# A change to a kernel

A Trainium2 kernel in raw Bass. Each change is traced through the code before it is run; then its result is given, and at the end why.

## The inputs

From the reference program:

~~~python
D_MODEL = 1024
BATCH = 1
SEQ = 512
DEPTH = 2
DEC_BATCH = 8
DEC_SEQ = 8
PAST_LEN = 2048
PAGE_SIZE = 128
N_EVEN = (DEPTH + 1) // 2
N_ODD = DEPTH // 2
HEAD_DIM = 64
H_DIFF = D_MODEL // 256
DV_DIFF = 2 * HEAD_DIM
H_DIL = D_MODEL // 128
ROT_DIM = HEAD_DIM // 4
ROPE_THETA = 500000.0
DIL_PATTERNS = ((128, 1), (512, 4), (2048, 16))
WIN_MAX = 2048
CONV_K = 31
D_CONV = D_MODEL
N_GROUPS = 4
E_PER_GROUP = 8
N_EXPERTS = N_GROUPS * E_PER_GROUP
TOP_K_INNER = 2
D_EXPERT = D_MODEL // 2
Q_BLOCK = 128
MOE_BLOCK = 128
EPS = 1e-6
NEG = -1e30
D_QK_DIFF = H_DIFF * HEAD_DIM
D_V_DIFF = H_DIFF * DV_DIFF
D_DIL = H_DIL * HEAD_DIM
D_PROJ = 4 * D_QK_DIFF + D_V_DIFF + 3 * D_DIL
D_MIX = D_V_DIFF + D_DIL
kernel_name = "hybrid_diffattn_dilated_conformer_hmoe_step"
~~~

The reference program's inputs, by name, type and shape:

~~~text
x_prompt: float32 [1, 512, 1024]
x_sample: float32 [8, 8, 1024]
cache_k_diff: float32 [1, 160, 128, 4, 128]
cache_v_diff: float32 [1, 160, 128, 4, 128]
cache_win_k: float32 [1, 8, 2048, 8, 64]
cache_win_v: float32 [1, 8, 2048, 8, 64]
state_conv: float32 [1, 8, 30, 1024]
page_table: int32 [8, 16]
norm_mix: float32 [2, 1024]
norm_ffn: float32 [2, 1024]
norm_final: float32 [1024]
w_in_attn: float32 [1, 1024, 3072]
lambda_q1: float32 [1, 64]
lambda_k1: float32 [1, 64]
lambda_q2: float32 [1, 64]
lambda_k2: float32 [1, 64]
subln_gain: float32 [1, 128]
w_out_attn: float32 [1, 1024, 1024]
w_pw1: float32 [1, 1024, 2048]
b_pw1: float32 [1, 2048]
w_dw: float32 [1, 31, 1024]
b_dw: float32 [1, 1024]
ln_conv_gain: float32 [1, 1024]
ln_conv_bias: float32 [1, 1024]
w_pw2: float32 [1, 1024, 1024]
b_pw2: float32 [1, 1024]
w_router_group: float32 [2, 1024, 4]
w_router_expert: float32 [2, 4, 1024, 8]
w_exp_gate: float32 [2, 32, 1024, 512]
w_exp_up: float32 [2, 32, 1024, 512]
w_exp_down: float32 [2, 32, 512, 1024]
~~~

## The kernel

This version passes the check below. Parts that the changes do not touch are left out, as marked.

~~~python
import math
from contextlib import ExitStack
import numpy as np
import concourse.bass as bass
from concourse import mybir
P = 128
D = 1024
KC = D // P
TP, TS = 512, 64
T = TP + TS
NT = 5
NB, NQ = 8, 8
PAST, PAGE = 2048, 128
NPG = PAST // PAGE
# ... lines 15 to 20 left out
PATTERNS = ((128, 1), (512, 4), (2048, 16))
NE, F = 32, 512
HB = 64
NX = 20
NPB, NXP = NE // 2, NX // 2
# ... lines 26 to 32 stand in the diff
def log_count(dist):
    dist = np.asarray(dist)
    n = sum(((dist >= 0) & (dist % d == 0) & (dist <= w)).astype(np.float32) for w, d in PATTERNS)
    return np.where(n > 0, np.log(np.maximum(n, 1)), NEG).astype(np.float32)
def constants():
    f = np.float32
    c = {}
    r, k = np.arange(P)[:, None], np.arange(P)[None, :]
    c["ident"] = np.eye(P, dtype=f)
    c["ones"] = np.ones((P, P), f)
    c["before"] = (r < k).astype(f)
    c["causal"] = np.where(k <= r, 0, NEG).astype(f)
    c["dilated"] = np.concatenate([log_count(P * d + r - k) for d in (3, 2, 1, 0)], 1)
    q = r % 8
    kk = np.arange(120)[None, :]
    off = kk - 56
    inside = (off >= 0) & (off < 8)
    c["new_diff"] = np.where(inside & (off <= q), 0, NEG).astype(f)
    c["new_win"] = np.where(inside, log_count(np.where(inside, q - off, 0)), NEG).astype(f)
    j = np.arange(NWIN)
    pos = np.where(j < 768, 16 * (j // 8) + j % 8, 1536 + j - 768)
    c["old_win"] = log_count(PAST + q - pos[None, :])
    pair = np.zeros((P, 32), f)
# ... lines 56 to 60 left out
    inv = (f(500000.0) ** (-np.arange(8, dtype=f) / f(8))).astype(f)
    rope = np.zeros((P, NT, 2, 8), f)
    for t in range(NT):
        p = (t * P + np.arange(P)) if t < 4 else PAST + np.arange(P) % 8
        ang = (p.astype(f)[:, None] * inv[None, :]).astype(f)
        rope[:, t, 0], rope[:, t, 1] = np.cos(ang), np.sin(ang)
    c["rope"] = rope.reshape(P, -1)
    sub = (np.arange(P) % 32) // 8
# ... lines 69 to 88 stand in the diff
          ("b_pw1", 16), ("router", 2 * KC * 36), ("lambdas", 4)]
def build(nc, x_prompt, x_sample, ck, cv, wk, wv, st_rows, st_cols, ptab, w_in, w_out, w_pw1, w_pw2,
          w_g, w_u, w_d, params, consts, vecs,
          y_p, y_s, nkd_p, nvd_p, nkd_s, nvd_s, nwk_p, nwv_p, nwk_s, nwv_s, ncv_p, ncv_s):
    f32, i32 = mybir.dt.float32, mybir.dt.int32
    ALU, ACT, AX = mybir.AluOpType, mybir.ActivationFunctionType, mybir.AxisListType
    ctx = ExitStack()
    def sb(name, shape, dt=f32):
        return ctx.enter_context(nc.sbuf_tensor(name, shape, dt))
    def sem(name):
        return ctx.enter_context(nc.semaphore(name))
    def scratch(name, shape):
# ... lines 101 to 107 stand in the diff
    big = sb("big", [P, 14848])
    cst_np = constants()
    ccol, o = {}, 0
    for name, a in cst_np.items():
        ccol[name] = (o, a.shape[1])
# ... lines 113 to 120 left out
    sti = sb("sti", [P, NB * NPG], i32)
    xgain = sb("xgain", [P, 2, KC])
    pt_sb = sti[0:1, :]
    def C(name):
        a, w = ccol[name]
        return cst[:, a:a + w]
    def PR(name):
        a, w = pcol[name]
        return par[:, a:a + w]
    xt = x[:, :].rearrange("p (t d) -> p t d", t=NT)
    ident, ones = C("ident"), C("ones")
# ... lines 132 to 138 stand in the diff
            v = v.rearrange("p (a b) -> p a b", a=shape[0])
        elif len(shape) == 3:
            v = v.rearrange("p (a b c) -> p a b c", a=shape[0], b=shape[1])
        return v
    def X(a, n, *shape):
# ... lines 144 to 149 left out
    qT = [B(0, 2048, 4, 512), B(6144, 2048, 4, 512)]
    kT = [B(2048, 2048, 4, 512), B(8192, 2048, 4, 512)]
    vP = [B(4096, 2048, 4, 512), B(10240, 2048, 4, 512)]
    qS = [B(12288, 576, 9, 4, 16), B(12800, 576, 9, 4, 16)]
    kS = [B(13312, 256, 4, 64), B(13568, 256, 4, 64)]
    vS = [B(13824, 512), B(14336, 512)]
    zrow = X(0, 2048, 4, 512)
    PTsb = X(0, 2048, 2, 2, 512)
    Ex = X(2048, 2048, 2, 2, 512)
    orow = X(4096, 256, 2, 128)
    orow4 = X(4352, 512, 4, 128)
    rtmp = X(4352, 256, 4, 8, 8)
    S_d, S_w = B(0, 2112), B(2112, 1344)
    KTs = B(3456, 4096, 8, 512)
    PT_d, PT_w = B(7552, 2176, 17, 128), B(9728, 1408, 11, 128)
    aux = X(0, 2048, 4, 512)
    O_all = [X(2048, 1024, 8, 128), X(3072, 1024, 8, 128)]
    Qcur = X(4096, 256, 2, 4, 32)
    comb, csq = B(0, 1024, 8, 128), B(1024, 1024, 8, 128)
    xn = B(11776, 2048, 2, D)
    Xg, XgT = B(0, 2048, 2, D), B(2048, 2048, 2, KC, P)
    sg, hb, hbT = B(4096, 512), B(4608, 512), B(5120, 512, 4, P)
    Y = B(5632, 2048, 2, D)
    y01 = B(7680, 4096, 2, 2, D)
    u_ext = B(0, KC * UE, KC, UE)
    cc = B(KC * UE, KC * T, KC, T)
    sig = B(11376, 2 * T, 2, T)
    mr = B(12528, 2 * T, 2, T)
    brow = big[0:1, 13680:13680 + D]
    crow_p, crow_s = B(12528, D)[0:CK - 1], B(12528 + D, D)[0:TS]
    osq = X(4864, 128)
    gf = B(0, D)
    ps = ctx.enter_context(nc.psum_tensor("ps", [P, 8, 512], f32))
    waited = sem("waited")
# ... lines 184 to 190 stand in the diff
    z_mm, z_copy, z_rope, z_tr, z_tev = sem("z_mm"), sem("z_copy"), sem("z_rope"), sem("z_tr"), sem("z_tev")
    z_out = [sem(f"z_out{i}") for i in range(4)]
    a_s, a_max, a_exp, a_p, a_t, a_ptev = sem("a_s"), sem("a_max"), sem("a_exp"), sem("a_p"), sem("a_t"), sem("a_ptev")
    r_slot, a_norm = sem("r_slot"), sem("a_norm")
    a_o, a_sq, a_row, a_ot, a_cat = sem("a_o"), sem("a_sq"), sem("a_row"), sem("a_ot"), sem("a_cat")
    q_ready, t_done, te_act, te_dve, s_mm = sem("q_ready"), sem("t_done"), sem("te_act"), sem("te_dve"), sem("s_mm")
    sd_ev, sw_ev, max_ready, exp_done = sem("sd_ev"), sem("sw_ev"), sem("max_ready"), sem("exp_done")
    pt_done, ptev_act, ptev_dve, pv_done, o_ev = sem("pt_done"), sem("ptev_act"), sem("ptev_dve"), sem("pv_done"), sem("o_ev")
# ... lines 199 to 205 stand in the diff
        for kind in ("m", "x"):
            m = {n: sem(f"{kind}{l}_{n}") for n in (
                "gathered0", "gathered1", "xt", "xgt", "g", "silu", "u", "hb", "ht", "hbt", "y", "yev",
                "scattered0", "scattered1") if (kind, n) != ("x", "scattered1")}
            moe.append(m)
    x_loaded = [[sem(f"x_loaded{l}_{kind}") for kind in ("g", "u", "d")] for l in range(2)]
    y_back = [sem("y_back0"), sem("y_back1")]
    y_used, tok_ready, code_ready = sem("y_used"), sem("tok_ready"), sem("code_ready")
    x_tok = [sem("x_tok0"), sem("x_tok1")]
    x_stored = [sem("x_stored0"), sem("x_stored1")]
    pw_mm, pw_sig, glu, state_in = sem("pw_mm"), sem("pw_sig"), sem("glu"), sem("state_in")
    cv_new, ln_sums, ln_squares, ln_steps = sem("cv_new"), sem("ln_sums"), sem("ln_squares"), sem("ln_steps")
    cv_ev, diagonals = sem("cv_ev"), sem("diagonals")
    class Steps:
# ... lines 220 to 230 left out
        def done(self):
            self.eng.wait_ge(self.s, self.n)
# ... lines 233 to 263 left out
    SC = 7680
    rcol = {"n": SC}
    def R(*shape):
        n = int(np.prod(shape))
        a = rcol["n"]
        rcol["n"] += n
        return B(a, n, *shape) if len(shape) > 1 else B(a, n)
    L = R(NT, 36)
    g_max, g_sub, g_exp, g_hit, g_top = R(NT), R(NT, 4), R(NT, 4), R(NT, 4), R(NT)
    g_one, g_pen, g_sum, e_all = R(NT, 4), R(NT, 4), R(NT), R(NT, NE)
    m_1, m_2, top, hit = R(NT), R(NT), R(NT), R(NT, NE)
    one = [R(NT, NE), R(NT, NE)]
# ... lines 276 to 289 stand in the diff
    block = ctx.enter_context(nc.Block())
    @block.sync
    def _(sp):
        sp.dma_start(xt[:, 0:4, :], x_prompt.rearrange("(t p) d -> p t d", p=P)).then_inc(x_first, 16)
        sp.dma_start(xt[0:TS, 4, :], x_sample).then_inc(x_first, 16)
        sp.dma_start(cst[:, :], consts).then_inc(consts_in, 16)
        sp.dma_start(par[:, :], params).then_inc(consts_in, 16)
        sp.dma_start(pt_sb, ptab).then_inc(consts_in, 16)
# ... lines 298 to 311 left out
        sp.wait_ge(consts_in, 48)
        def request(b, s_free):
            pages = [sp.value_load(pt_sb[0:1, bass.ds(b * NPG + i, 1)], min_val=0, max_val=ck.shape[0] - 1)
                     for i in range(NPG)]
            for half in range(2):
                s_free(half)
                for i in range(8):
                    sp.dma_start(slot(half, 8)[:, i, :],
                                 ck[bass.ds(pages[8 * half + i], 1)].rearrange("a p c -> (a p) c")
                                 ).then_inc(loaded[half], 16)
            for src, s, a in ((wk, 4, 0), (wv, 5, 1)):
# ... lines 323 to 325 left out
                else:
                    for half in range(2):
                        s_free(2 + half)
                        for i in range(8):
                            sp.dma_start(slot(2 + half, 8)[:, i, :],
                                         cv[bass.ds(pages[8 * half + i], 1)].rearrange("a p c -> (a p) c")
                                         ).then_inc(loaded[2 + half], 16)
# ... lines 333 to 335 left out
                far = one[0:1536].rearrange("(t g r) c -> t g r c", t=6, r=16)[:, :, 0:8]
                for i in range(6):
                    sp.dma_start(slot(s, 8)[:, i, :], far[i]).then_inc(loaded[s], 16)
# ... lines 339 to 363 left out
        def expert_load(l, e, par, kind, done):
            t = eslots(par)[kind]
            src = (w_g, w_u, w_d)[kind][bass.ds(e + NE * l, 1)].rearrange("a r c -> (a r) c")
            src = src.rearrange("(p k) c -> p k c", p=P)
            sp.dma_start(slot(t, 8 if kind < 2 else 4), src).then_inc(loaded[t] if done is None else done, 16)
        def moe_weights(l):
            m, mx = moe[2 * l], moe[2 * l + 1]
            for kind in range(3):
                for par_ in range(2):
# ... lines 373 to 381 left out
                            sp.wait_ge(pv_done, (NB - 1) * 8 + 8)
                    else:
                        if s < 2:
                            sp.wait_ge(p_mm, 2 * NT + NT * (s + 1))
# ... lines 386 to 392 stand in the diff
                        sp.sem_inc(waited)
                    else:
# ... lines 395 to 401 stand in the diff
                with sp.If(n_pairs > j):
                    for kind in range(3):
                        if kind < 2:
                            sp.wait_ge(m["gu"[kind]], NPB + 1)
                            sp.wait_ge(mx["gu"[kind]], j + 1)
                            sp.sem_inc(waited)
                        else:
                            sp.wait_ge(m["y"], 2 * NPB + 1)
                            sp.wait_ge(mx["y"], 2 * j + 1)
                            sp.sem_inc(waited)
                        for par_ in range(2):
                            e = sp.value_load(sti[0:1, bass.ds(2 * j + XE + par_, 1)], min_val=0, max_val=NE - 1)
                            expert_load(l, e, par_, kind, x_loaded[l][kind])
# ... lines 415 to 427 left out
    def _(act):
# ... lines 429 to 557 left out
        def layer_ffn(l):
            fence()
            act.wait_ge(r_ev, 3 * l + 1)
            A_(g_exp, g_sub, ACT.Exp).then_inc(r_exp, 1)
            act.wait_ge(r_ev, 3 * l + 2)
            A_(e_exp, e_dif, ACT.Exp).then_inc(r_exp, 1)
# ... lines 564 to 571 left out
            act.wait_ge(m["scattered0"], 16 * NPB // 2)
# ... lines 573 to 624 left out
    def _(dve):
        V = nc.vector
        S = Steps(dve, dve_step)
        fence = Fence(dve, "dve")
        def link(ins):
            S(ins)
            S.done()
        V.memset(st[:, :], 1.0).then_inc(zeroed, 1)
        dve.wait_ge(zeroed, 1)
        dve.wait_ge(consts_in, 48)
# ... lines 635 to 644 left out
        def rstd(o, i, n):
            p, w = o.shape
            v, half, t = (st[0:p, a:a + w] for a in (70, 78, 86))
# ... lines 648 to 655 left out
        def norm(u):
            dve.wait_ge(norm_sq, u + 1)
            rstd(st[:, 5:10], st[:, 0:5], D)
            def turned(t):
# ... lines 660 to 662 left out
                V.tensor_tensor(act_t[:, :, t * P:t * P + r], src[:, :, 0:r],
                                gain[:, u, :].unsqueeze(2).broadcast_to((P, KC, r)), ALU.mult).then_inc(norm_ev, 1)
# ... lines 665 to 697 left out
        for n in range(6):
            for t in range(NT):
# ... lines 700 to 716 left out
                V.tensor_tensor(x2, rtmp[0:r, 2], rtmp[0:r, 3], ALU.add).then_inc(z_rope, 1)
# ... lines 718 to 724 left out
        def out_of_bank(m):
            if 0 <= m < NI:
# ... lines 727 to 732 left out
                else:
                    if m > 4:
                        dve.wait_ge(a_ot, turned_before(m - 4) + 1)
                    V.tensor_tensor(orow[:, c % 2, :].rearrange("p (j d) -> p j d", j=2),
                                    ps[:, 6, 0:P].rearrange("p (j d) -> p j d", j=2),
                                    recip(m).unsqueeze(2).broadcast_to((P, 2, HD)), ALU.mult).then_inc(a_row, 1)
# ... lines 739 to 744 left out
        def into_cat(m):
            if 0 <= m < NI and ITEMS[m][1] == 1:
                qt, kind, c = ITEMS[m]
                done = turned_before(m)
                q = slice(qt * P, (qt + 1) * P)
                dve.wait_ge(a_ot, done + 1)
                V.tensor_copy(act_t[:, 4 + c, q], ps[:, 7, 0:P]).then_inc(a_cat, 1)
                if c == 3:
                    dve.wait_ge(a_ot, done + 2)
                    V.tensor_scalar(act_t[:, 0:4, q], ps[:, 7, :].rearrange("p (c q) -> p c q", c=4), PR("subln"),
                                    1.0 - LAM_INIT, ALU.mult, ALU.mult).then_inc(a_cat, 1)
        for s in range(NI + 3):
# ... lines 757 to 773 left out
            if s < NI:
# ... lines 775 to 781 left out
                if kind == 0:
# ... lines 783 to 785 left out
                    V.scalar_tensor_tensor(Ex[:, s % 2, 0, 0:n], Ex[:, s % 2, 1, 0:n], rc[:, 1:2],
                                           Ex[:, s % 2, 0, 0:n], ALU.mult, ALU.add).then_inc(a_p, 1)
# ... lines 788 to 807 left out
        with dve.Fori(0, NB) as b:
# ... lines 809 to 815 left out
            def sw(g):
# ... lines 817 to 819 left out
                V.scalar_tensor_tensor(S_w[:, at:at + n], ps[:, 2 + g % 2, 0:n], SCALE,
                                       C("old_win")[:, at:at + n], ALU.mult, ALU.add).then_inc(sw_ev, 1)
# ... lines 822 to 830 left out
            V.scalar_tensor_tensor(S_w[:, NWIN:NWIN + TS], ps[:, 2, TS:2 * TS], SCALE,
                                   cst[:, bass.ds(at + a1, TS)], ALU.mult, ALU.add).then_inc(sw_ev, 1)
# ... lines 833 to 842 left out
            V.tensor_copy(Qcur[:, 1, :, 0:16],
                          qS[1][:, bass.ds(b + 1, 1), :, :].rearrange("p a h c -> p (a h) c")).then_inc(q_ready, 1)
# ... lines 845 to 867 left out
        V.tensor_tensor(c32, c32, st[0:32, 54:62].unsqueeze(2).broadcast_to((32, NB, P)), ALU.mult).then_inc(f_ev, 1)
        dve.wait_ge(f_mm, 2)
        new = act_t[:, :, TP:T].rearrange("p k (b q) -> p k b q", b=NB)
        wide = ps[:, 3:5, :].rearrange("p a (b h c) -> p (a b) h c", b=4, h=4)
        for h in range(4):
            V.tensor_scalar(new[:, h], ps[:, 2, 0:256].rearrange("p (b h q) -> p b h q", b=NB, h=4)[:, :, h, :],
                            PR("subln"), 1.0 - LAM_INIT, ALU.mult, ALU.mult)
            for j in range(2):
                p = slice(64 * j, 64 * j + 64)
                V.tensor_copy(new[p, 4 + h], wide[p, :, h, 8 * j:8 * j + 8])
        fence()
        def residual(u):
            for i in range(2 * NT):
                n, t = divmod(i, NT)
                r = rows(t)
                dve.wait_ge(p_mm, u * 2 * NT + i + 1)
                xx = xt[0:r, t, n * 512:(n + 1) * 512]
                V.tensor_tensor(xx, xx, ps[0:r, i % 4, :], ALU.add).then_inc(p_ev, 1)
# ... lines 886 to 893 left out
        def xgt_step(l, m, n, par_, free):
# ... lines 895 to 897 left out
            V.tensor_tensor(XgT[:, par_], ps[:, 2:4, :].rearrange("p a (k c) -> p (a k) c", k=4),
                            xgain[:, l, :].unsqueeze(2).broadcast_to((P, KC, P)),
                            ALU.mult).then_inc(m["xgt"], 1)
        def layer_ffn(l):
# ... lines 902 to 908 stand in the diff
            def wide_(a, n):
                return a.unsqueeze(2).broadcast_to((P, NT, n))
            def first_hit(o, v, m, rank_, n, top_, tmp):
                link(V.tensor_tensor(tmp, v, wide_(m, n), ALU.is_equal))
                link(V.tensor_tensor(tmp, tmp, rank_.unsqueeze(1).broadcast_to((P, NT, n)), ALU.mult))
                link(V.tensor_reduce(top_, tmp, AX.X, ALU.max))
                link(V.tensor_tensor(o, tmp, wide_(top_, n), ALU.is_equal))
            link(V.tensor_reduce(g_max, Lg, AX.X, ALU.max))
            V.tensor_tensor(g_sub, Lg, wide_(g_max, 4), ALU.subtract).then_inc(r_ev, 1)
            first_hit(g_one, Lg, g_max, C("group_rank"), 4, g_top, g_hit)
            link(V.tensor_scalar(g_pen, g_one, 1.0, 1e30, ALU.subtract, ALU.mult))
            e4 = e_all.rearrange("p t (g e) -> p t g e", g=4)
            for g in range(4):
                S(V.tensor_tensor(e4[:, :, g, :], Le[:, :, 8 * g:8 * g + 8],
                                  g_one[:, :, g:g + 1].broadcast_to((P, NT, 8)), ALU.mult))
            S.done()
            for g in range(4):
                S(V.tensor_tensor(e4[:, :, g, :], e4[:, :, g, :],
                                  g_pen[:, :, g:g + 1].broadcast_to((P, NT, 8)), ALU.add))
            S.done()
            link(V.tensor_reduce(m_1, e_all, AX.X, ALU.max))
            first_hit(one[0], e_all, m_1, C("expert_rank"), NE, top, hit)
            link(V.scalar_tensor_tensor(e_all, one[0], -2e30, e_all, ALU.mult, ALU.add))
            link(V.tensor_reduce(m_2, e_all, AX.X, ALU.max))
            V.tensor_tensor(e_dif, m_2, m_1, ALU.subtract).then_inc(r_ev, 1)
            first_hit(one[1], e_all, m_2, C("expert_rank"), NE, top, hit)
            link(V.tensor_tensor(both, one[0], one[1], ALU.add))
            V.tensor_tensor(both, both, wide_(C("valid"), NE), ALU.mult).then_inc(r_ev, 1)
            dve.wait_ge(r_exp, 2 * l + 1)
            link(V.tensor_reduce(g_sum, g_exp, AX.X, ALU.add))
            dve.wait_ge(r_exp, 2 * l + 2)
# ... lines 940 to 951 stand in the diff
                S(V.tensor_copy(dst[:, 0:k], src[:, 0:k]))
                link(V.tensor_tensor(dst[:, k:NE], src[:, k:NE], src[:, 0:NE - k], ALU.add))
# ... lines 954 to 979 stand in the diff
            hb_after(m, l)
            fence()
        def hb_after(m, l):
            mx = moe[2 * l + 1]
            hb_step(m, 0)
            xgt_step(l, m, 1, 1, None)
            with dve.Fori(0, NPB // 2 - 1) as j:
# ... lines 987 to 990 left out
            hb_step(m, NPB - 1)
            n_pairs = dve.value_load(sti[0:1, XN:XN + 1], min_val=0, max_val=NXP)
            with dve.Fori(0, NXP) as j:
# ... lines 994 to 996 left out
            for t in range(NT):
                r = rows(t)
                dve.wait_ge(y_back[t % 2], 16 * (l * (3 - t % 2) + t // 2 + 1))
                link(V.scalar_tensor_tensor(xt[0:r, t], y01[0:r, t % 2, 0], wts[0:r, 0, t:t + 1], xt[0:r, t],
                                            ALU.mult, ALU.add))
                V.scalar_tensor_tensor(xt[0:r, t], y01[0:r, t % 2, 1], wts[0:r, 1, t:t + 1], xt[0:r, t],
                                       ALU.mult, ALU.add).then_inc(y_used, 1)
# ... lines 1004 to 1007 left out
        def gate(ch):
# ... lines 1009 to 1011 left out
            S(V.scalar_tensor_tensor(u_ext[:, ch, CK - 1:CK - 1 + HALF], ps[:, bank, 0:HALF], ba,
                                     sig[:, ch % 2, 0:HALF], ALU.add, ALU.mult))
# ... lines 1014 to 1016 left out
            V.scalar_tensor_tensor(us[:, ch, :, CK - 1:], ps[:, bank + 1, rest:HALF].rearrange("p (b q) -> p b q", b=NB),
                                   ba, sig[:, ch % 2, TP:T].rearrange("p (b q) -> p b q", b=NB),
                                   ALU.add, ALU.mult).then_inc(glu, 1)
        def taps(ch):
            dve.wait_ge(glu, ch + 1)
            S.done()
            for j in range(CK):
                for o, i in ((cc[:, ch, 0:TP], u_ext[:, ch, j:j + TP]),
# ... lines 1025 to 1027 left out
                    else:
                        dve.wait_ge(dve_step, S.n - 1)
# ... lines 1030 to 1043 left out
        link(V.tensor_scalar(mean.rearrange(halves, h=2), ps[:, 0:2, 0:HALF], 1.0 / D, None, ALU.mult))
        V.tensor_tensor(cc, cc, mean.unsqueeze(1).broadcast_to((P, KC, T)), ALU.subtract).then_inc(ln_steps, 1)
        dve.wait_ge(ln_sums, KC + 1)
        V.tensor_scalar(inv.rearrange(halves, h=2), ps[:, 2:4, 0:HALF], 1.0 / D, EPS, ALU.mult, ALU.add).then_inc(ln_steps, 1)
# ... lines 1048 to 1066 left out
    def _(pe):
        fence = Fence(pe, "pe")
        mm = nc.tensor.matmul
        def turn(o, i, n=P):
            return nc.tensor.transpose(o, i, ident[0:n, 0:n])
# ... lines 1072 to 1085 left out
        pe.wait_ge(consts_in, 48)
        pe.wait_ge(lam_ready, 1)
        mm(ps[:, 7, 0:2], ones, st[:, 22:24], start=True, stop=True).then_inc(lam_mm, 1)
# ... lines 1089 to 1117 left out
        for s in range(NI + 3):
# ... lines 1119 to 1153 left out
            if 0 <= m < NI and ITEMS[m][1] == 1:
                qt, kind, c = ITEMS[m]
                done = turned_before(m)
                pe.wait_ge(a_row, m + 1)
                if done:
                    pe.wait_ge(a_cat, done)
                turn(ps[:, 7, 0:P], orow[:, c % 2, :]).then_inc(a_ot, 1)
                if c == 3:
                    pe.wait_ge(a_norm, qt + 1)
                    pe.wait_ge(a_cat, done + 1)
# ... lines 1164 to 1264 left out
        for i in range(2):
            ins = mm(ps[0:32, i, :], C("pair"), O_all[0][:, 4 * i:4 * i + 4, :].rearrange("p b d -> p (b d)"),
                     start=True, stop=True)
        ins.then_inc(f_mm, 1)
        for b in range(NB):
            turn(ps[:, 3 + b // 4, (b % 4) * P:(b % 4 + 1) * P], O_all[1][:, b, :])
        pe.wait_ge(f_ev, 2)
        for b in range(NB):
            ins = turn(ps[:, 2, 32 * b:32 * b + 32], comb[0:32, b, :], 32)
        ins.then_inc(f_mm, 1)
        fence()
        def project(u, src, done):
            for i in range(2 * NT):
                n, t = divmod(i, NT)
                r = rows(t)
                if t == 0:
                    pe.wait_ge(loaded[n], done[n])
                if i >= 4:
                    pe.wait_ge(p_ev, u * 2 * NT + i - 3)
                if u:
                    mm(ps[0:r, i % 4, :], ones[0:1, 0:r], brow[:, n * 512:(n + 1) * 512], start=True, stop=False)
                for k in range(KC):
                    ins = mm(ps[0:r, i % 4, :], src[:, k, t * P:t * P + r], slot(n, 8)[:, k, :],
# ... lines 1288 to 1290 left out
        fence()
        def xt_step(m, n, par_, gathered):
            pe.wait_ge(m[f"gathered{par_}"], gathered)
            pe.wait_ge(m["xgt"], n + 1)
# ... lines 1295 to 1312 stand in the diff
                ins = turn(ps[:, 4, k * P:(k + 1) * P], hb.rearrange("s (q k) -> s k q", k=4)[:, k, :])
            ins.then_inc(m["ht"], 1)
            weights(2)
            pe.wait_ge(m["hbt"], n + 2)
# ... lines 1317 to 1324 stand in the diff
        def layer_ffn(l):
            def logits(t):
                r = rows(t)
                pe.wait_ge(norm_ev, NT * (1 + 2 * l) + t + 1)
                for k in range(KC):
                    ins = mm(ps[0:r, 7, t * 36:(t + 1) * 36], act_t[:, k, t * P:t * P + r], router[:, l, k, :],
                             start=(k == 0), stop=(k == KC - 1))
                if t == NT - 1:
                    ins.then_inc(r_mm, 1)
# ... lines 1334 to 1349 stand in the diff
            def weights(turns):
                def w(kind):
                    for par_ in range(2):
                        s = eslots(par_)[kind]
# ... lines 1354 to 1369 stand in the diff
            n_pairs = pe.value_load(sti[0:1, XN:XN + 1], min_val=0, max_val=NXP)
            with pe.Fori(0, NXP // 2) as j:
                for par_ in range(2):
                    with pe.If(n_pairs > 2 * j + par_):
                        def x_weights(kind):
                            pe.wait_ge(x_loaded[l][kind], j * 64 + (par_ + 1) * 32)
                        xt_step(mx, 2 * j + par_, par_, j * 16 + 16)
                        gu_step(mx, 2 * j + par_, 0, x_weights)
                        down_step(mx, 2 * j + par_, x_weights)
# ... lines 1379 to 1382 left out
        for ch in range(KC):
# ... lines 1384 to 1389 left out
            for i in range(2):
                for h in range(2):
                    for k in range(KC):
                        ins = mm(ps[:, 4 * (ch % 2) + 2 * i + h, 0:HALF],
# ... lines 1394 to 1409 left out
        for ch in range(KC):
            c0 = (ch % 4) * P
            turn(ps[0:CK - 1, 4 + ch // 4, c0:c0 + P], u_ext[:, ch, last:last + CK - 1])
            if ch == 0:
                pe.wait_ge(cv_new, 1)
            ins = turn(ps[0:TS, 6 + ch // 4, c0:c0 + P], act_t[:, ch, 0:TS])
# ... lines 1416 to 1418 left out
        for h in range(2):
            for ch in range(KC):
                ins = mm(ps[:, h, 0:HALF], ones, cc[:, ch, h * HALF:(h + 1) * HALF], start=(ch == 0), stop=(ch == KC - 1))
        ins.then_inc(ln_sums, 1)
        for ch in range(KC):
            pe.wait_ge(ln_squares, ch + 1)
            for h in range(2):
                ins = mm(ps[:, 2 + h, 0:HALF], ones, sig[:, ch % 2, h * HALF:(h + 1) * HALF],
# ... lines 1427 to 1434 left out
    def _(pool):
        G = Steps(pool, pool_step)
        fence = Fence(pool, "pool")
        IDX = bass.IndirectOffsetOnAxis
        def load_x(src_p, src_s):
            pool.dma_start(xt[:, 0:4, :], src_p.rearrange("(t p) d -> p t d", p=P)).then_inc(x_in, 16)
# ... lines 1441 to 1458 stand in the diff
        n_v = 0
        for n in range(6):
            for t in range(NT):
                if n not in outs:
                    continue
# ... lines 1464 to 1466 left out
                if n in qtab:
                    k = qtab[n] * NT + t
                    pool.wait_ge(z_rope, k + 1)
                    src = zrow[0:rows(t), k % 4, :]
# ... lines 1471 to 1483 left out
        def layer_ffn(l):
            for t in range(NT):
                r = rows(t)
                pool.wait_ge(norm_rows, NT * (1 + 2 * l) + t + 1)
                pool.dma_start(h_rows[l][t * P:t * P + r], xn[0:r, t % 2, :]).then_inc(rows_out2[t % 2], 16)
            for i in range(2):
                pool.wait_ge(rows_out2[i], 16 * (3 - i) * (l + 1))
# ... lines 1491 to 1506 stand in the diff
                pool.indirect_dma_start(Xg[:, par_, :], None, h_rows[l], IDX(tokS[:, par_:par_ + 1], 0),
                                        bounds_check=T - 1, oob_is_err=False).then_inc(mm_[f"gathered{par_}"], 16)
            def scatter_dma(mm_, par_):
                pool.indirect_dma_start(y_rows[l], IDX(codeS[:, par_:par_ + 1], 0), Y[:, par_, :], None,
                                        bounds_check=2 * T - 1, oob_is_err=False).then_inc(mm_[f"scattered{par_}"], 16)
            def do_gather(mm_, xt_needed, par_, block_, ready):
# ... lines 1513 to 1515 left out
                pool.tensor_copy(tokS[:, par_:par_ + 1], tokI[:, block_]).then_inc(tok_ready, 1)
# ... lines 1517 to 1519 left out
            def do_scatter(mm_, n, par_, block_, used, ready):
# ... lines 1521 to 1525 left out
                pool.tensor_copy(codeS[:, par_:par_ + 1], codeI[:, block_]).then_inc(code_ready, 1)
# ... lines 1527 to 1529 left out
            base = l * NPB
            for par_ in range(2):
                do_gather(m, None, par_, slice(par_, par_ + 1), base + par_ + 1)
            for par_ in range(2):
                do_gather(m, par_ + 1, par_, slice(2 + par_, 3 + par_), base + 3 + par_)
                do_scatter(m, par_, par_, slice(par_, par_ + 1), None, base + 1 + par_)
            with pool.Fori(1, NPB // 2 - 1) as j:
                for par_ in range(2):
                    do_gather(m, 2 * j + par_ + 1, par_, bass.ds(2 * j + 2 + par_, 1), 2 * j + (base + 3 + par_))
                    do_scatter(m, 2 * j + par_, par_, bass.ds(2 * j + par_, 1), j * 16, 2 * j + (base + 1 + par_))
            n_pairs = pool.value_load(sti[0:1, XN:XN + 1], min_val=0, max_val=NXP)
            def extra_gather(i, par_, block_, copies):
                pool.tensor_copy(tokS[:, par_:par_ + 1], sti[:, block_]).then_inc(x_tok[l], 1)
# ... lines 1543 to 1551 left out
            for par_ in range(2):
                pool.wait_ge(m[f"scattered{par_}"], 16 * NPB // 2)
                pool.sem_inc(waited)
            def extra_scatter(i, block_):
                pool.wait_ge(mx["yev"], 2 * i + 3)
                pool.sem_inc(waited)
                pool.tensor_copy(codeS[:, 0:1], sti[:, bass.ds(block_ + NTB, 1)]).then_inc(x_stored[l], 1)
# ... lines 1559 to 1603 left out
        pool.dma_start(gf, vecs[1:2, :].broadcast_to((P, D))).then_inc(x_in, 16)
# ... lines 1605 to 1658 left out
~~~

## The check

Each version is built for the chip and then run in the instruction-level simulator with its race detector on. The run must end, and the outputs must be finite and agree with the reference within bounds. A version can fail by a data race, a semaphore race, a deadlock, NaN or inf, wrong values, a read of memory that it has not written, or a refusal by the build. The simulator fills memory that was never written with NaN and refuses most reads of bytes that still belong to an earlier tile.

## Change 1, to the kernel above

~~~diff
--- before.py
+++ after.py
@@ -26,7 +26,8 @@
 CK = 31
 NWIN = 1280
 UE = CK - 1 + TP + NB * (CK - 1 + NQ)
-FAR = 4.0e6
+FAR = 65536
+NWIDE = 6
 HALF = T // 2
 def rows(t):
     return P if t < 4 else TS
@@ -69,20 +70,18 @@
     c["coef_one"] = (sub != 1).astype(f)[:, None]
     c["coef_lam"] = -(sub == 1).astype(f)[:, None]
     e = np.arange(NE, dtype=f)
-    c["expert_rank"] = np.broadcast_to(NE - e, (P, NE)).astype(f)
-    c["expert_base"] = np.broadcast_to(HB * e, (P, NE)).astype(f)
-    c["expert_shift"] = np.broadcast_to(HB * (NE - 1 - e), (P, NE)).astype(f)
+    c["expert_rank"] = np.broadcast_to(NE - e + FAR * (e < 2), (P, NE)).astype(f)
     c["group_rank"] = np.broadcast_to(4 - np.arange(4, dtype=f), (P, 4)).astype(f)
-    code = np.zeros((P, 2, NT, 2), f)
+    code = np.zeros((P, 2, NT), f)
     for t in range(NT):
-        for s in range(2):
-            code[:, s, t, 0] = t * P + np.arange(P)
-            code[:, s, t, 1] = 2 * (t * P + np.arange(P)) + s
+        for k in range(2):
+            code[:, k, t] = 2 * (t * P + np.arange(P)) + k - FAR
     c["codes"] = code.reshape(P, -1)
     valid = np.ones((P, NT), f)
     valid[TS:, 4] = 0
     c["valid"] = valid
-    c["extra_no"] = np.broadcast_to(np.arange(NX, dtype=f), (P, NX)).astype(f)
+    c["count_up"] = np.broadcast_to(np.arange(P, dtype=f), (P, P)).astype(f)
+    c["block_start"] = np.broadcast_to(P * np.arange(NPB + NXP + 1, dtype=f), (P, NPB + NXP + 1)).astype(f)
     c["extra_pair"] = np.broadcast_to(2 * np.arange(NXP, dtype=f), (P, NXP)).astype(f)
     return c
 PARAMS = [("gain", 32), ("subln", 1), ("w_dw", KC * CK), ("b_dw", KC), ("ln_g", KC), ("ln_b", KC),
@@ -101,7 +100,6 @@
         return nc.dram_tensor(name, shape, f32).ap()
     h_rows = [scratch(f"h_rows{l}", (T, D)) for l in range(2)]
     y_rows = [scratch(f"y_rows{l}", (2 * T, D)) for l in range(2)]
-    table = [scratch(f"table{l}", ((NPB + NXP) * P, 2)) for l in range(2)]
     ring = sb("ring", [P, 6, 4096])
     x = sb("x", [P, NT * D])
     act_t = sb("act_t", [P, KC, T])
@@ -132,7 +130,7 @@
     gain = PR("gain").rearrange("p (u k) -> p u k", u=4)
     router = PR("router").rearrange("p (l k e) -> p l k e", l=2, k=KC)
     rope = C("rope").rearrange("p (t s d) -> p t s d", t=NT, s=2)
-    codes = C("codes").rearrange("p (s t c) -> p s t c", s=2, t=NT)
+    codes = C("codes")
     def B(a, n, *shape):
         v = big[:, a:a + n]
         if len(shape) == 2:
@@ -184,7 +182,7 @@
     stage = {n: sem(f"stage_{n}") for n in ("pe", "act", "dve", "pool")}
     act_step, dve_step, pool_step = sem("act_step"), sem("dve_step"), sem("pool_step")
     loaded = [sem(f"loaded{s}") for s in range(6)]
-    consts_in, table_io, xgain_in = sem("consts_in"), sem("table_io"), sem("xgain_in")
+    consts_in, xgain_in = sem("consts_in"), sem("xgain_in")
     rows_out2 = [sem(f"rows_out_{i}") for i in range(2)]
     out_done, copy_done = sem("out_done"), sem("copy_done")
     norm_sq, norm_rows, norm_tr, norm_ev = sem("norm_sq"), sem("norm_rows"), sem("norm_tr"), sem("norm_ev")
@@ -199,7 +197,7 @@
     aux_in = [sem("auxk_in"), sem("auxv_in")]
     f_mm, f_ev, x_first, x_in = sem("f_mm"), sem("f_ev"), sem("x_first"), sem("x_in")
     p_mm, p_ev = sem("p_mm"), sem("p_ev")
-    r_mm, r_ev, r_exp = sem("r_mm"), sem("r_ev"), sem("r_exp")
+    r_mm, r_ev, r_exp, r_table = sem("r_mm"), sem("r_ev"), sem("r_exp"), sem("r_table")
     lam_mm, lam_exp, lam_ready, zeroed = sem("lam_mm"), sem("lam_exp"), sem("lam_ready"), sem("zeroed")
     moe = []
     for l in range(2):
@@ -276,14 +274,23 @@
     e_dif, e_exp, both = R(NT), R(NT), R(NT, NE)
     rank, slot_f, pick = R(NT, NE), R(NT, NE), R(NT, NE)
     count, more, pre_a, pre_b, shift_f = R(NE), R(NE), R(NE), R(NE), R(NE)
-    slots, x_hit, x_exp, x_pair = R(2, NT), R(NX, NE), R(NX), R(NXP)
-    assert rcol["n"] <= SC + 2560
-    tab = B(SC + 2560, 256, P, 2)[0:NPB + NXP]
+    order, tail, e_pos, e_cap, e_top, tmp_a, tmp_b = R(NE), R(NE), R(NE), R(NE), R(NE), R(NE), R(NE)
+    slots, x_exp, x_pair, e_list = R(2 * NT), R(NX), R(NXP), R(NE)
+    hi, lo = R(2 * NT), R(2 * NT)
+    shared = R(2 * NT * P)
+    larger = shared[:, 0:NE * NE].rearrange("p (a b) -> p a b", a=NE)
+    in_block = shared.rearrange("p (i s) -> p i s", i=2 * NT)
+    assert rcol["n"] <= 11776
+    rcol["n"] = 13824
+    NTB = NPB + NXP
+    past, of_block = R(2 * NT, NTB + 1), R(2 * NT, NTB)
+    assert rcol["n"] <= 14848
+    at_rank = shared[0:1, 0:NE * NE].rearrange("p (a b) -> p a b", a=NE)
+    x_hit = shared[0:1, 0:NX * NE].rearrange("p (a b) -> p a b", a=NX)
     wts = st[:, 100:110].rearrange("p (s t) -> p s t", s=2)
-    NTB = NPB + NXP
     tokI, codeI = sti[:, 0:NTB], sti[:, NTB:2 * NTB]
-    tokS, codeS, slotI = sti[:, 52:54], sti[:, 54:56], sti[:, 100:110]
-    XE, XN = 56, 56 + NX
+    tokS, codeS = sti[:, 52:54], sti[:, 54:56]
+    XE, XN, UL = 56, 56 + NX, 80
     wdw = PR("w_dw").rearrange("p (c j) -> p c j", c=KC)
     us = u_ext[:, :, CK - 1 + TP:].rearrange("p c (b w) -> p c b w", b=NB)
     PE_CH = (KC - 2, KC - 1)
@@ -386,7 +393,10 @@
                         else:
                             sp.wait_ge(pw_mm, (KC + 1, KC + 3)[s - 2] if s < 4 else KC)
                     expert_load(l, par_, par_, kind, None)
+            sp.wait_ge(r_slot, 2 * l + 1)
             with sp.Fori(1, NPB) as j:
+                e = [sp.value_load(sti[0:1, bass.ds(2 * j + UL + par_, 1)], min_val=0, max_val=NE - 1)
+                     for par_ in range(2)]
                 for kind in range(3):
                     if kind < 2:
                         sp.wait_ge(m["gu"[kind]], j + 1)
@@ -395,7 +405,7 @@
                         sp.wait_ge(m["y"], 2 * j + 1)
                         sp.sem_inc(waited)
                     for par_ in range(2):
-                        expert_load(l, 2 * j + par_, par_, kind, None)
+                        expert_load(l, e[par_], par_, kind, None)
             sp.wait_ge(r_slot, 2 * l + 2)
             n_pairs = sp.value_load(sti[0:1, XN:XN + 1], min_val=0, max_val=NXP)
             with sp.Fori(0, NXP) as j:
@@ -902,7 +912,7 @@
             norm(1 + 2 * l)
             fence()
             link(V.memset(L, 0.0))
-            dve.wait_ge(r_mm, 3 * l + 1)
+            dve.wait_ge(r_mm, 4 * l + 1)
             S(V.tensor_copy(L[:, 0:4, :], ps[:, 7, 0:144].rearrange("p (t e) -> p t e", t=4)))
             link(V.tensor_copy(L[0:TS, 4, :], ps[0:TS, 7, 144:180]))
             Lg, Le = L[:, :, 0:4], L[:, :, 4:36]
@@ -940,12 +950,30 @@
             link(V.scalar_tensor_tensor(g_sum, e_exp, 1.0, g_sum, ALU.add, ALU.mult))
             link(V.reciprocal(wts[:, 0], g_sum))
             link(V.tensor_tensor(wts[:, 1], wts[:, 0], e_exp, ALU.mult))
-            dve.wait_ge(r_mm, 3 * l + 2)
-            S(V.tensor_copy(rank, ps[:, 6, 0:160].rearrange("p (t e) -> p t e", t=NT)))
-            S(V.tensor_copy(count, ps[:, 6, 160:192]))
-            S.done()
-            link(V.tensor_scalar(more, count, float(HB), None, ALU.is_gt))
-            for i in range(2, T // HB):
+            dve.wait_ge(r_mm, 4 * l + 2)
+            link(V.tensor_copy(count, ps[:, 6, 160:192]))
+            link(V.scalar_tensor_tensor(e_top, count, float(NE), C("expert_rank"), ALU.mult, ALU.add))
+            link(V.tensor_tensor(larger, e_top.unsqueeze(1).broadcast_to((P, NE, NE)),
+                                 e_top.unsqueeze(2).broadcast_to((P, NE, NE)), ALU.is_gt))
+            link(V.tensor_reduce(order, larger, AX.X, ALU.add))
+            small = float(NE - NWIDE)
+            S(V.tensor_scalar(tail, order, small, None, ALU.is_ge))
+            S(V.tensor_scalar(tmp_a, order, 2.0, -2.0, ALU.mult, ALU.add))
+            link(V.tensor_scalar(tmp_b, order, -3.0, 65.0 - NWIDE, ALU.mult, ALU.add))
+            S(V.tensor_tensor(tmp_a, tmp_a, order, ALU.max))
+            link(V.tensor_tensor(tmp_b, tmp_b, tail, ALU.mult))
+            S(V.scalar_tensor_tensor(tmp_a, order, float(NWIDE), tmp_a, ALU.add, ALU.min))
+            link(V.tensor_scalar(e_cap, order, 2.0, None, ALU.is_ge))
+            S(V.tensor_tensor(e_pos, tmp_a, tmp_b, ALU.add))
+            link(V.scalar_tensor_tensor(e_cap, order, float(2 + NWIDE), e_cap, ALU.is_ge, ALU.subtract))
+            link(V.tensor_tensor(e_cap, e_cap, tail, ALU.add))
+            link(V.tensor_scalar(e_cap, e_cap, -32.0, float(HB), ALU.mult, ALU.add))
+            S(V.tensor_scalar(e_top, e_pos, float(HB), None, ALU.mult))
+            link(V.tensor_tensor(count, count, e_cap, ALU.subtract))
+            S(V.scalar_tensor_tensor(e_top, tail, 32.0, e_top, ALU.mult, ALU.add))
+            link(V.tensor_scalar(more, count, 0.0, None, ALU.is_gt))
+            S(V.tensor_tensor(e_top, e_top, e_cap, ALU.add))
+            for i in range(1, T // HB):
                 link(V.scalar_tensor_tensor(more, count, float(HB * i), more, ALU.is_gt, ALU.add))
             src, dst = more, pre_a
             for k in (1, 2, 4, 8, 16):
@@ -954,26 +982,45 @@
                 src, dst = dst, (pre_b if dst is pre_a else pre_a)
             incl = src
             link(V.tensor_tensor(shift_f, incl, more, ALU.subtract))
-            link(V.scalar_tensor_tensor(shift_f, shift_f, float(HB), C("expert_shift"), ALU.mult, ALU.add))
-            link(V.scalar_tensor_tensor(slot_f, rank, float(HB), shift_f.unsqueeze(1).broadcast_to((P, NT, NE)),
+            link(V.scalar_tensor_tensor(shift_f, shift_f, float(HB), e_top, ALU.mult, ALU.subtract))
+            link(V.tensor_scalar(shift_f, shift_f, float(P * NPB), None, ALU.add))
+            dve.wait_ge(r_mm, 4 * l + 3)
+            link(V.tensor_tensor(rank, ps[:, 6, 0:160].rearrange("p (t e) -> p t e", t=NT),
+                                 e_cap.unsqueeze(1).broadcast_to((P, NT, NE)), ALU.subtract))
+            link(V.scalar_tensor_tensor(slot_f, rank, 0.0, shift_f.unsqueeze(1).broadcast_to((P, NT, NE)),
                                         ALU.is_ge, ALU.mult))
             link(V.tensor_tensor(slot_f, slot_f, rank, ALU.add))
-            link(V.tensor_tensor(slot_f, slot_f, C("expert_base").unsqueeze(1).broadcast_to((P, NT, NE)), ALU.add))
+            link(V.tensor_tensor(slot_f, slot_f, e_top.unsqueeze(1).broadcast_to((P, NT, NE)), ALU.add))
             for s in range(2):
                 link(V.tensor_tensor(pick, slot_f, one[s], ALU.mult))
-                link(V.tensor_reduce(slots[:, s], pick, AX.X, ALU.add))
-            V.tensor_copy(slotI, slots.rearrange("p s t -> p (s t)")).then_inc(r_slot, 1)
+                link(V.tensor_reduce(slots[:, s * NT:(s + 1) * NT], pick, AX.X, ALU.add))
+            NS = 2 * NT
+            link(V.tensor_tensor(past, slots.unsqueeze(2).broadcast_to((P, NS, NTB + 1)),
+                                 C("block_start").unsqueeze(1).broadcast_to((P, NS, NTB + 1)), ALU.is_ge))
+            S(V.tensor_reduce(hi, past[:, :, 1:], AX.X, ALU.add))
+            link(V.tensor_tensor(of_block, past[:, :, 0:NTB], past[:, :, 1:], ALU.subtract))
+            S(V.scalar_tensor_tensor(lo, hi, -float(P), slots, ALU.mult, ALU.add))
+            link(V.tensor_tensor(of_block, of_block, codes.unsqueeze(2).broadcast_to((P, NS, NTB)), ALU.mult))
+            V.tensor_tensor(in_block, lo.unsqueeze(2).broadcast_to((P, NS, P)),
+                            C("count_up").unsqueeze(1).broadcast_to((P, NS, P)), ALU.is_equal).then_inc(r_table, 1)
+            dve.wait_ge(r_mm, 4 * l + 4)
+            link(V.tensor_scalar(codeI, ps[:, 5, 0:NTB], float(FAR), None, ALU.add))
+            V.tensor_scalar(tokI, codeI, 1, None, ALU.arith_shift_right).then_inc(r_table, 1)
             r0 = slice(0, 1)
-            link(V.tensor_tensor(x_hit[r0], incl[r0].unsqueeze(1).broadcast_to((1, NX, NE)),
-                                 C("extra_no")[r0].unsqueeze(2).broadcast_to((1, NX, NE)), ALU.is_le))
-            link(V.tensor_reduce(x_exp[r0], x_hit[r0], AX.X, ALU.add))
+            nums = C("count_up")[r0]
+            link(V.tensor_tensor(at_rank, e_pos[r0].unsqueeze(1).broadcast_to((1, NE, NE)),
+                                 nums[:, 0:NE].unsqueeze(2).broadcast_to((1, NE, NE)), ALU.is_equal))
+            link(V.tensor_tensor(at_rank, at_rank, nums[:, 0:NE].unsqueeze(1).broadcast_to((1, NE, NE)), ALU.mult))
+            link(V.tensor_reduce(e_list[r0], at_rank, AX.X, ALU.add))
+            V.tensor_copy(sti[r0, UL:UL + NE], e_list[r0]).then_inc(r_slot, 1)
+            link(V.tensor_tensor(x_hit, incl[r0].unsqueeze(1).broadcast_to((1, NX, NE)),
+                                 nums[:, 0:NX].unsqueeze(2).broadcast_to((1, NX, NE)), ALU.is_le))
+            link(V.tensor_reduce(x_exp[r0], x_hit, AX.X, ALU.add))
             link(V.tensor_scalar(x_exp[r0], x_exp[r0], float(NE - 1), None, ALU.min))
             link(V.tensor_copy(sti[r0, XE:XE + NX], x_exp[r0]))
             link(V.tensor_tensor(x_pair[r0], C("extra_pair")[r0], incl[r0, NE - 1:NE].broadcast_to((1, NXP)), ALU.is_lt))
             link(V.tensor_reduce(x_exp[r0, 0:1], x_pair[r0], AX.X, ALU.add))
             V.tensor_copy(sti[r0, XN:XN + 1], x_exp[r0, 0:1]).then_inc(r_slot, 1)
-            dve.wait_ge(r_mm, 3 * l + 3)
-            link(V.tensor_copy(sti[:, 0:2 * NTB], ps[:, 5, 0:2 * NTB]))
             fence()
             m, mx = moe[2 * l], moe[2 * l + 1]
             xgt_step(l, m, 0, 0, None)
@@ -1295,18 +1342,21 @@
             for k in range(KC):
                 ins = turn(ps[:, 2 + k // 4, (k % 4) * P:(k % 4 + 1) * P], Xg[:, par_, :].rearrange("s (q k) -> s k q", k=KC)[:, k, :])
             ins.then_inc(m["xt"], 1)
-        def gu_step(m, n, par_, weights):
+        def parts(wide):
+            if wide:
+                return [(slice(32 * c, 32 * c + 32), int(c == 3)) for c in range(4)]
+            return [(slice(w * HB, (w + 1) * HB), w) for w in range(2)]
+        def gu_step(m, n, par_, weights, wide=False):
             pe.wait_ge(m["xgt"], n + 2)
             for i, (name, used) in enumerate((("g", "silu"), ("u", "hb"))):
                 pe.wait_ge(m[used], n + 1)
                 weights(i)
                 for k in range(KC):
-                    for w in range(2):
-                        half = slice(w * HB, (w + 1) * HB)
+                    for half, w in parts(wide):
                         ins = mm(ps[half, i, :], XgT[:, par_, k, half], slot(eslots(w)[i], 8)[:, k, :],
                                  start=(k == 0), stop=(k == KC - 1))
                 ins.then_inc(m[name], 1)
-        def down_step(m, n, weights):
+        def down_step(m, n, weights, wide=False):
             pe.wait_ge(m["hb"], n + 2)
             pe.wait_ge(m["hbt"], n + 1)
             for k in range(4):
@@ -1317,8 +1367,7 @@
             for h in range(2):
                 pe.wait_ge(m["yev"], 2 * n + 1)
                 for k in range(4):
-                    for w in range(2):
-                        half = slice(w * HB, (w + 1) * HB)
+                    for half, w in parts(wide):
                         ins = mm(ps[half, 5 + h, :], hbT[:, k, half],
                                  slot(eslots(w)[2], 4)[:, k, h * 512:(h + 1) * 512], start=(k == 0), stop=(k == 3))
                 ins.then_inc(m["y"], 1)
@@ -1334,16 +1383,19 @@
             norm(1 + 2 * l, logits)
             fence()
             pe.wait_ge(r_ev, 3 * l + 3)
-            for t in range(NT):
-                for i in range(t + 1):
-                    mm(ps[:, 6, t * NE:(t + 1) * NE], C("before") if i == t else ones, both[:, i, :],
-                       start=(i == 0), stop=(i == t))
             for i in range(NT):
                 ins = mm(ps[:, 6, 160:192], ones, both[:, i, :], start=(i == 0), stop=(i == NT - 1))
             ins.then_inc(r_mm, 1)
-            pe.wait_ge(table_io, 32 + (l + 1) * 16 * 11)
-            for i in range(2):
-                ins = turn(ps[:, 5, NTB * i:NTB * (i + 1)], tab[:, :, i], NTB)
+            for t in range(NT):
+                for i in range(t + 1):
+                    ins = mm(ps[:, 6, t * NE:(t + 1) * NE], C("before") if i == t else ones, both[:, i, :],
+                             start=(i == 0), stop=(i == t))
+            ins.then_inc(r_mm, 1)
+            pe.wait_ge(r_table, 2 * l + 1)
+            for i in range(2 * NT):
+                r = rows(i % NT)
+                ins = mm(ps[:, 5, 0:NTB], in_block[0:r, i, :], of_block[0:r, i, :],
+                         start=(i == 0), stop=(i == 2 * NT - 1))
             ins.then_inc(r_mm, 1)
             fence()
             m, mx = moe[2 * l], moe[2 * l + 1]
@@ -1354,16 +1406,23 @@
                         pe.wait_ge(loaded[s], turns * 16 + moe_base(l, s))
                 return w
             xt_step(m, 0, 0, 16)
-            with pe.Fori(0, NPB // 2 - 1) as j:
-                gu_step(m, 2 * j, 0, weights(2 * j + 1))
-                xt_step(m, 2 * j + 1, 1, j * 16 + 16)
-                down_step(m, 2 * j, weights(2 * j + 1))
+            gu_step(m, 0, 0, weights(1))
+            xt_step(m, 1, 1, 16)
+            down_step(m, 0, weights(1))
+            with pe.Fori(0, NWIDE // 2) as j:
+                gu_step(m, 2 * j + 1, 1, weights(2 * j + 2), True)
+                xt_step(m, 2 * j + 2, 0, j * 16 + 32)
+                down_step(m, 2 * j + 1, weights(2 * j + 2), True)
+                gu_step(m, 2 * j + 2, 0, weights(2 * j + 3), True)
+                xt_step(m, 2 * j + 3, 1, j * 16 + 32)
+                down_step(m, 2 * j + 2, weights(2 * j + 3), True)
+            with pe.Fori(NWIDE // 2, NPB // 2 - 1) as j:
                 gu_step(m, 2 * j + 1, 1, weights(2 * j + 2))
                 xt_step(m, 2 * j + 2, 0, j * 16 + 32)
                 down_step(m, 2 * j + 1, weights(2 * j + 2))
-            gu_step(m, NPB - 2, 0, weights(NPB - 1))
-            xt_step(m, NPB - 1, 1, 16 * NPB // 2)
-            down_step(m, NPB - 2, weights(NPB - 1))
+                gu_step(m, 2 * j + 2, 0, weights(2 * j + 3))
+                xt_step(m, 2 * j + 3, 1, j * 16 + 32)
+                down_step(m, 2 * j + 2, weights(2 * j + 3))
             gu_step(m, NPB - 1, 1, weights(NPB))
             down_step(m, NPB - 1, weights(NPB))
             pe.wait_ge(m["yev"], 2 * NPB + 1)
@@ -1441,18 +1500,12 @@
             pool.dma_start(xt[0:TS, 4, :], src_s).then_inc(x_in, 16)
         for q in with_lead:
             pool.sem_inc(q)
-        far = B(0, 256)[0:NPB + NXP]
-        G(nc.gpsimd.memset(far, FAR))
-        G.done()
-        for l in range(2):
-            pool.dma_start(table[l].rearrange("(b s) c -> b (s c)", s=P), far).then_inc(table_io, 16)
         for l in range(2):
             for a in range(KC):
                 c0 = pcol["gain"][0] + KC * (1 + 2 * l) + a
                 pool.dma_start(xgain[16 * a:16 * a + 16, l, :],
                                params[:, c0:c0 + 1].rearrange("(b k) o -> b (k o)", k=KC),
                                allow_slow_non_contiguous=True).then_inc(xgain_in, 16)
-        pool.wait_ge(table_io, 32)
         pool.wait_ge(xgain_in, 16 * 2 * KC)
         fence()
         outs = {1: (nkd_p, nkd_s), 2: (nvd_p, nvd_s), 4: (nwk_p, nwk_s), 5: (nwv_p, nwv_s)}
@@ -1491,16 +1544,6 @@
             fence()
             G(nc.gpsimd.memset(Xg, 0.0))
             G.done()
-            pool.wait_ge(r_slot, 2 * l + 1)
-            for s in range(2):
-                for t in range(NT):
-                    r = rows(t)
-                    pool.indirect_dma_start(table[l], IDX(slotI[0:r, s * NT + t:s * NT + t + 1], 0),
-                                            codes[0:r, s, t, :], None,
-                                            bounds_check=(NPB + NXP) * P - 1, oob_is_err=False).then_inc(table_io, 16)
-            pool.wait_ge(table_io, 32 + l * 16 * 11 + 160)
-            pool.dma_start(tab.rearrange("b s c -> b (s c)"),
-                           table[l].rearrange("(b s) c -> b (s c)", s=P)).then_inc(table_io, 16)
             fence()
             m, mx = moe[2 * l], moe[2 * l + 1]
             def gather_dma(mm_, par_):
~~~

### Trace

1. Hunks in order.
- `FAR = 65536`, `NWIDE = 6`.
- Constants: `expert_rank` gains `FAR * (e < 2)`, `codes` shrinks to 10 columns, and `count_up` (128) and `block_start` (27) replace `expert_base`, `expert_shift` and `extra_no`.
- DRAM `table`, `tab`, `table_io` and `slotI` go. `r_table` arrives.
- `big`: new `R` columns, with `past` and `of_block` from 13824. `UL = 80` in `sti`.
- SP reads expert numbers from `UL` after `r_slot`.
- DVE: sorting by count, caps 96/64/32, one-hot tables. `r_mm` goes to four steps per layer.
- PE: `parts(wide)`; counts now come before ranks in bank 6; the table matmul is in bank 5; the block loops are shifted.
- Pool: memset, table scatters and table load are removed.

2. Space. `R` from 7680: 180+70+205+175+320+170+480+160+224+72+20+1280 = 3356, so it ends at 11036, below 11776. `past` is 270 and `of_block` 260, ending at 14354 ≤ 14848. In SBUF, `ring` 98304, `x` 20480, `act_t` 18432 and `big` 59392 make 196608. Visible constants come to 2874 columns, 11496 bytes. Printed params are 901 columns, 3604. `sti` is 512 and `xgain` 64. That is 212284, against about 212,800, leaving about 500 for `st`, whose printed columns reach 110 (440 bytes). Constants grew by 155−94 = 61 columns. The total seems to fit; lines 56 to 60 and 113 to 120 are left out, so it cannot be finished.

3. Positions by order. `tmp_a = min(order+6, max(order, 2*order-2))`. Orders 0, 1 give 0, 1; orders 2..7 give 2, 4..12; orders 8..25 give 14..31. The tail, 26..31, gives order+6+59−3·order = 65−2·order: 13, 11..3. All 32 positions occur once. `e_cap`: −1 for 2..7 gives 96, +1 for the tail gives 32, 0 gives 64. Tail base is 64·13+32 = 6·128+96, which matches `parts`: columns 0..95 on slot 0, 96..127 on slot 1. The geometry agrees.

4. Which expert has position 0? SP loads the first block with `expert_load(l, par_, par_, kind, None)`, that is expert 0 in half 0 and expert 1 in half 1, before any sort. DVE computes `e_top = count*32 + expert_rank`; expert 0 has 65568 and expert 1 has 65567. Both get the same `FAR`. With counts 30 and 40, e_top is 66528 and 66847, so expert 1 has order 0 and position 0. Its tokens would then meet expert 0's weights. `UL` is read only from index 2 upward, so nothing mends this. It is wrong whenever count[1] > count[0] in either layer; the drawn counts are not visible. This is a possible F.

5. Chain on the DVE. `S(tail)`, `S(tmp_a)`, `link(tmp_b)`: link waits for all. `S(tmp_a max)` is followed by a link before `min`; the next link covers `e_pos`. `S(e_top)` comes before `link(count)`, `S(e_top tail)` before `link(more)`, and `S(e_top + e_cap)` before the linked loop. `hi` is closed by the `of_block` link, `lo` by the next link. No unordered read.

6. The tables. A slot gives `past[b]-past[b+1]`, one-hot at its block, and `lo = slot-128*hi`. PE waits `r_table >= 2*l+1`, raised by `in_block` after the linked `of_block`. Rows are limited to 64 for t = 4, so invalid tokens drop out. An empty cell is 0+65536, beyond `2*T-1`; its token 32768 is beyond `T-1`. Integers are exact below 2^24. `shared` is overwritten by `at_rank` only after `r_mm` 4l+4, after PE's reads. Ordered.

7. Removed pool block. The `table_io` waits in PE and pool go together with their increments. `r_slot` still rises twice per layer: `UL` at 2l+1, `XN` at 2l+2, which SP awaits. The `r_mm` waits 4l+1..4l+4 match logits, counts, ranks and table.

8. PE loops. First: block 0, `xt(1)`. Wide j=0..2 handles blocks 1..6; j=0 gives `xt(3,1,32)`, the second gather on parity 1. The second loop j=3..6 handles 7..14; its last `xt(15)` needs 128 = 16·8. Block 15 follows. Wide outputs start at partitions 0, 32, 64, 96, each its own quadrant, so each `start` clears only its own bits, by the Trainium skill's PSUM page. Sound.

9. Bank 6. PE issues five count matmuls:
`ins = mm(ps[:, 6, 160:192], ones, both[:, i, :], ...)`, `ins.then_inc(r_mm, 1)`,
and with no wait between goes on to
`ins = mm(ps[:, 6, t * NE:(t + 1) * NE], ...)`, then the second increment.
DVE does `dve.wait_ge(r_mm, 4 * l + 2)` and then `link(V.tensor_copy(count, ps[:, 6, 160:192]))`. In layer 0 the value 2 is reached by the counts alone; the fifteen rank matmuls are then free to write bank 6, on all 128 partitions.
Is there an order after all? DVE waits for 4l+3 only much later, before `rank`. PE waits for nothing from DVE until `r_table`. So the count read and the rank writes are concurrent.

10. Do the disjoint columns 160..191 and 0..159 save it? The Trainium skill's PSUM page says a TensorE write and a VectorE read of one bank and quadrant collide even at disjoint columns, and that guarding must be by bank and quadrant, not by address. Every quadrant is shared here. Before the change one increment followed both groups, so the read came after all bank 6 writes; the split removed that order. DVE may be late because of its `r_exp` waits, but lateness is no order. The conflict stands in both layers.

11. Operands elsewhere. `tokI` shifts an int32 `codeI` by 1, after a link. The `codeI` write goes to SBUF, and its PSUM input is single. The `rank` subtraction has one PSUM input and one SBUF input. Nothing else arises.

12. Weighing. The bank 6 conflict is unordered on every schedule and is met first, in layer 0's routing, before any expert result. The expert 0/1 swap depends on counts and would appear only in the outputs. The forecast is a data race by PSUM bank between the count copy and the rank matmuls, with wrong values as the runner-up.

Verdict before the run: it fails with a data race (chance of passing: 17 in 100).

### Result

The version failed with a data race.

~~~text
PsumBankConflict: PSUM bank conflict (core 0): DVE READ(ps) and the earlier PE WRITE(ps) both use PSUM bank 6, partitions 0-31, and nothing orders them: the earlier instruction is PE instruction #3129 and engine DVE is only synchronized with PE instructions through #3120.
Prior Instruction I-6860 :  PE Matmult out=[dt.float32@ps_set+3168:[[4096, 128], [1, 32]]] in=[dt.float32@big_set+8704:[[14848, 128], [1, 32]], dt.float32@cst_set+128:[[2874, 128], [1, 128]]] start_tensor_calc=False stop_tensor_calc=False tile_size=(128, 128) tile_position=(0, 0) 
Current Instruction I-3695 : DVE TensorCopy wait:S[r_mm]>=2 out=[dt.float32@big_set+9280:[[14848, 128], [1, 32]]] in=[dt.float32@ps_set+3232:[[4096, 128], [1, 32]]]  update:S[dve_step]++1
~~~

## Trying a fix

Step 9 found it: the DVE read at `ps_set+3232` is the `count` copy on `r_mm>=2`, and PE #3129 at `+3168` writes rank columns 96 to 127, past the ordered #3120. Counts need their own bank. Step 4's swap of experts 0 and 1 is mended too.

~~~diff
--- before.py
+++ after.py
@@ -71,5 +71,5 @@
     c["coef_lam"] = -(sub == 1).astype(f)[:, None]
     e = np.arange(NE, dtype=f)
-    c["expert_rank"] = np.broadcast_to(NE - e + FAR * (e < 2), (P, NE)).astype(f)
+    c["expert_rank"] = np.broadcast_to(NE - e + FAR * np.maximum(2 - e, 0), (P, NE)).astype(f)
     c["group_rank"] = np.broadcast_to(4 - np.arange(4, dtype=f), (P, 4)).astype(f)
     code = np.zeros((P, 2, NT), f)
@@ -952,5 +952,5 @@
             link(V.tensor_tensor(wts[:, 1], wts[:, 0], e_exp, ALU.mult))
             dve.wait_ge(r_mm, 4 * l + 2)
-            link(V.tensor_copy(count, ps[:, 6, 160:192]))
+            link(V.tensor_copy(count, ps[:, 7, 160:192]))
             link(V.scalar_tensor_tensor(e_top, count, float(NE), C("expert_rank"), ALU.mult, ALU.add))
             link(V.tensor_tensor(larger, e_top.unsqueeze(1).broadcast_to((P, NE, NE)),
@@ -1385,5 +1385,5 @@
             pe.wait_ge(r_ev, 3 * l + 3)
             for i in range(NT):
-                ins = mm(ps[:, 6, 160:192], ones, both[:, i, :], start=(i == 0), stop=(i == NT - 1))
+                ins = mm(ps[:, 7, 160:192], ones, both[:, i, :], start=(i == 0), stop=(i == NT - 1))
             ins.then_inc(r_mm, 1)
             for t in range(NT):
~~~

Bank 7 held the logits, which DVE copied before `r_ev` 3l+3, so the count writes are ordered; rank and table matmuls stay in banks 6 and 5. Expert 0 now leads expert 1 by at least 65537, above the largest count term 576*32 = 18432, and tie ranks stay distinct and exact. No space is added. Left-out lines and numerics in the new tables remain the risk. Chance of passing: 84 in 100.

The patched version passed the check.

The run confirms that moving the counts to bank 7 clears the conflict; the patched version was not run on a chip. The patch cures the fault and gives up no overlap. "Counts need their own bank" is too strict: an order between the count copy and the rank matmuls would do too, as with the one increment after both groups before the change, though it gives up the overlap. By the printed lines bank 5 would also serve, since its table matmuls wait on `r_table`, which DVE raises after the count copy. The `expert_rank` hunk was not tested alone, so its need on the drawn counts is unproven. "by at least 65537" is true of the rank, where the lead is exactly that; in `e_top` it is at least 65537 − 18432 = 47105.

## Why change 1 failed

The rule that decides is the one on the Trainium skill's PSUM page: two engines on one bank and quadrant collide at disjoint columns too. Before the change the ranks were issued first and one increment on the last count matmul covered both groups, since MATMULs complete in program order. A chip would be exposed: where the accesses overlap, the page reports error status 1004 and wrong read data (not run).

The trace in hindsight. The forecast of the race was right. Steps 9 and 10 decided it, and they hold: the split increment, the missing return wait, and the bank-and-quadrant rule.

The result closes step 2's doubt: the program was built.

Step 4's second fault follows from the code: expert 1 takes position 0 when count[1] > count[0], while half 0 holds expert 0's weights. No run shown reached the outputs with it in place, so whether the drawn counts bring it about stays open. The patched version removes the dependence on them. Step 5 rests on the left-out body of `Steps`.

To carry over. When one semaphore increment after two matmul groups is split in two, check that the reader released by the first increment shares no PSUM bank and quadrant with the group still being issued, whatever the columns, unless another wait orders the two.
